# A change to a kernel

A Trainium2 kernel in raw Bass. Each change is traced through the code before it is run; then its result is given, and at the end why.

## The inputs

From the reference program:

~~~python
D_MODEL = 1024
BATCH = 1
SEQ = 256
DEPTH = 2
N_META = 16
N_A_LAYERS = DEPTH // 2
N_B_LAYERS = DEPTH - N_A_LAYERS
CONV_W = 3
N_HEADS = 8
QK_NOPE_DIM = 128
QK_ROPE_DIM = 64
V_DIM = 128
Q_RANK = 384
KV_RANK = 256
ROPE_THETA = 10000.0
Q_BLOCK = 128
N_GROUPS = 8
EXPERTS_PER_GROUP = 8
N_EXPERTS = N_GROUPS * EXPERTS_PER_GROUP
TOP_K_IN_GROUP = 2
D_EXPERT = 256
EXPERT_BLOCK = 128
NORM_EPS = 1e-6
MIX_WIDTH = 2 * D_MODEL
HEAD_DIM = 128
HGRN_WIDTH = MIX_WIDTH // 2
NSA_WIDTH = MIX_WIDTH - HGRN_WIDTH
HGRN_HEADS = HGRN_WIDTH // HEAD_DIM
NSA_HEADS = NSA_WIDTH // HEAD_DIM
NSA_KV_GROUPS = 2
NSA_HEADS_PER_GROUP = NSA_HEADS // NSA_KV_GROUPS
KV_WIDTH = NSA_KV_GROUPS * HEAD_DIM
N_BRANCHES = 3
HGRN_CHUNK = 64
CMP_BLOCK = 32
CMP_STRIDE = 16
SEL_BLOCK = 64
N_SELECT = 16
WINDOW = 512
ROPE_THETA_2 = 500000.0
ROT_DIM = HEAD_DIM // 4
FORCE_SCORE = 1e4
IN_COLS = sum(IN_SPLITS)
_drawn_inputs = setup_inputs
def setup_inputs(seed=0):
    out = dict(first_inputs(seed))
    for name, value in second_inputs(seed + 1).items():
        if name != "x":
            out[name + "_2"] = value
    return out
def setup_inputs(seed=0):
    import zlib
    import numpy as np
    out = dict(_drawn_inputs(seed))
    spreads = {}
    factors = {'kv_norm_g': 6.676,
     'ckv_norm_g': 6.503,
     'cq_norm_g': 8.0,
     'cmp_pos_k_2': 8.0,
     'cmp_b1_k_2': 64.0,
     'cmp_b1_v_2': 8.0}
    for name, (base, spread) in spreads.items():
        noise = np.random.default_rng([zlib.crc32(name.encode()), seed]).standard_normal(out[name].shape)
        drawn = base * np.exp(spread * noise) if base else spread * noise
        out[name] = __import__('jax').numpy.asarray(drawn.astype(out[name].dtype))
    for name, factor in factors.items():
        out[name] = (out[name] * factor).astype(out[name].dtype)
    return out
~~~

## The kernel

This version passes the check below. Parts that the changes do not touch are left out, as marked.

~~~python
from contextlib import ExitStack
# ... lines 2 to 7 stand in the diff
ACT = mybir.ActivationFunctionType
AX = mybir.AxisListType.X
P = 128
D = 1024
DC = D // P
META = 16
SEQ = 256
T = META + SEQ
TT = 3
TP = TT * P
HEADS = 8
# ... lines 19 to 24 stand in the diff
QUADS = NE // 4
SLOT = 32
ROUNDS = -(-T // SLOT)
QU = 12
MLA_SCALE = 192.0 ** -0.5
# ... lines 30 to 39 left out
ARENA = 30440
F_F, F_Q, F_NQ, F_KS, F_KW, F_KC, F_VC, F_HZ, F_NZ = 0, 8, 16, 24, 26, 28, 30, 32, 40
SPLITS = dict(hq=1024, hf=1024, hi=1024, hz=1024, nq=1024, kc=256, vc=256, ks=256, vs=256, kw=256, vw=256, ng=24, nz=1024)
def units_2():
    at, first = 0, {}
# ... lines 45 to 48 left out
    for name, kind, to in (("hf", "f", F_F), ("hq", "f", F_Q), ("hi", "v", 0), ("kc", "f", F_KC), ("vc", "f", F_VC),
                           ("ks", "f", F_KS), ("kw", "f", F_KW), ("nq", "f", F_NQ), ("vs", "v", 4), ("vw", "v", 5),
                           ("nz", "f", F_NZ), ("hz", "f", F_HZ)):
        for u in range(SPLITS[name] // 256):
            out.append((first[name] + 256 * u, kind, to + u * (2 if kind == "f" else 1)))
    return out, first["ng"]
COLUMNS_2, GATE_COLUMN = units_2()
UNITS_2 = [(kind, to) for _, kind, to in COLUMNS_2]
U_HF, U_HI, U_KC, U_VC, U_KS, U_KW, U_NQ, U_VS, U_VW, U_NZ, U_HZ = 0, 8, 12, 13, 14, 15, 16, 20, 21, 22, 26
FIRST = [("unit", u) for u in range(U_KC)]
JOBS = [[("unit", U_KC), ("unit", U_VC)],
        [("unit", U_KS)],
        [("unit", U_KW), ("rot", U_KS)],
        [("c1", 0), ("unit", U_NQ), ("rot", U_KW)],
        [("c1", 1), ("unit", U_NQ + 1), ("rot", U_NQ)],
# ... lines 64 to 67 left out
BEFORE_HEADS = [("unit", U_NZ), ("unit", U_NZ + 1)]
IN_HEADS = [("unit", u) for u in range(U_NZ + 2, U_HZ + 4)]
MAKES = FIRST + [m for job in JOBS for m in job] + BEFORE_HEADS + IN_HEADS
def tiles_2():
    at, out = 0, {}
    for what, n in MAKES:
        at += 2 if what == "unit" else 1
        out[what, n] = at
    return out, at
MADE, LAYER_TILES = tiles_2()
# ... lines 78 to 80 left out
VEC = dict(mix0=8, mix1=8, ffn0=8, ffn1=8, convw=24, kvg=8, ckvg=2, cqg=3, fing=8,
           pre0=8, pre1=8, post0=8, post1=8, lbl=16, on0=1, on1=1,
           b1k0=1, b1k1=1, b1v0=1, b1v1=1, posk0=32, posk1=32, posv0=32, posv1=32,
           w2k0=128, w2k1=128, w2v0=128, w2v1=128, wng0=192, wng1=192, wr0=576, wr1=576)
def offsets(table):
    at, out = 0, {}
# ... lines 87 to 91 left out
VEC_AT, VEC_N = offsets(VEC)
class Turns:
    def __init__(self, eng):
        self.eng, self.seen = eng, {}
    def next(self, sem, k=1):
        self.seen[sem.name] = self.seen.get(sem.name, 0) + k
        self.eng.wait_ge(sem, self.seen[sem.name])
class Chain(Turns):
    def __init__(self, eng, sem):
        super().__init__(eng)
        self.sem = sem
# ... lines 103 to 105 left out
        self.next(sem)
def build(nc, h_in, consts_in, vecs_in, dense, experts, out):
    with ExitStack() as ctx:
        def sb(name, shape, dt=F32):
# ... lines 110 to 118 stand in the diff
        squares = x2_flat[:, :].rearrange("p (c t) -> p c t", c=DC)
# ... lines 120 to 143 stand in the diff
                    v = v.rearrange("p (a b) -> p a b", a=shape[0])
                if len(shape) == 3:
                    v = v.rearrange("p (a b c) -> p a b c", a=shape[0], b=shape[1])
                return v
        eps_set, tokens_in, const_in = sem("eps_set"), sem("tokens_in"), sem("const_in")
        landed = [sem(f"landed{s}") for s in range(RING)]
        nrm_sq, nrm_sum, nrm_root, nrm_out = (sem(n) for n in ("nrm_sq", "nrm_sum", "nrm_root", "nrm_out"))
        dve_chain, act_chain = sem("dve_chain"), sem("act_chain")
        cv_pe, cv_c, cv_y = sem("cv_pe"), sem("cv_c"), sem("cv_y")
        pr_done, pr_add = sem("pr_done"), sem("pr_add")
        MOE = ("landed0 landed1 landed2 landed3 landed4 landed5 used lg_done xr_done xr_ready dg_ready exp_done "
               "route_ready rank_done iter_ready st_ready stw_ready stw_done prep_done xs_ready sw_ready silu_done h_ready "
               "ht_done ht_ready dn_done ya_ready yd_ready cmb_done add_done").split()
        moe_sem = [{n: sem(f"m{layer}_{n}") for n in MOE} for layer in range(2)]
        ml = {n: sem(f"mla_{n}") for n in ("a_done a_copied kr_copied pj_done pj_copied krot_done kr_ready rot_done q_ready sc_done "
                                           "mx_ready e_done p_ready pt_done pt_copied pv_done o_ready").split()}
        b2 = {n: sem(f"b2_{n}") for n in (
# ... lines 161 to 167 stand in the diff
        cv_csb, cv_z, cv_t = a(2, T), a(T + 2), a(T)
        a = Place()
        mo_n, mo_row = a(DC, TP), a(TT, D)
        mo_xs, mo_st, mo_stw, mo_sw = a(DC, P), a(TT, 4, SLOT), a(TT, 4, SLOT), a(TP)
        mo_silu, mo_h, mo_ht, mo_y = a(2 * P), a(2 * P), a(2, P), a(D)
        mo_rank, mo_w, mo_a, mo_tmp = a(TT, NE), a(TT, NE), a(TT, NE), a(TT, NE)
        r8 = [a(TT, 8) for _ in range(10)]
        r1 = [a(TT) for _ in range(10)]
        r_c, r_gt, r_n = a(1), a(ROUNDS), a(1)
        a = Place()
        ml_kv, ml_q = a(DC, T), a(DC, T)
        ml_ckv, ml_ckvn, ml_cq, ml_cqn, ml_sq = a(2, T), a(2, T), a(3, T), a(3, T), a(5, T)
        ml_kr, ml_krz, ml_rt = a(T), a(2, T), a(4, T)
        ml_kn, ml_v, ml_qn = a(HEADS, T), a(TT, D), a(HEADS, T)
        ml_qr = a(HEADS // 2, T)
        ml_e, ml_pt = [a(3 * P + T), a(3 * P + T)], [a(2 * T), a(2 * T)]
# ... lines 184 to 189 stand in the diff
        under = a.at
        b_at = a(PAIRS, P)
        b_lb, b_lbi, b_lbt, b_bl, n_gate = a(2, 8), a(2, 8), a(2, 8), a(8), a(2, 24)
        n_rt = a(2, SEQ)
        n_c1 = [a(2, NCMP), a(2, NCMP)]
# ... lines 195 to 200 stand in the diff
        a = Place(over)
        n_kc, n_vc, n_crt = a(2, NCMP), a(2, P), a(2, NCMP)
        a = Place(over + HEADS * SEQ)
        n_e = [a(2, 3 * P) for _ in range(2)]
        n_pt = [a(2, 4 * P) for _ in range(2)]
        n_st = [(a(4), a(4), a(4)) for _ in range(2)]
        n_cs, n_cmx, n_csum = a(2, HEADS * NCMP), a(2 * HEADS), a(2 * HEADS)
        assert a.at <= over + 3 * HEADS * SEQ
        def wide(v):
            return v.rearrange("p a b -> p (a b)")
        block = ctx.enter_context(nc.Block())
        @block.sync
        def _(sp):
            sp.dma_start(wide(hT[:, :, :]), h_in).then_inc(tokens_in, 16)
            sp.dma_start(consts[:, :], consts_in).then_inc(const_in, 16)
            sp.dma_start(vecs[:, :], vecs_in).then_inc(const_in, 16)
            free = [None] * RING
            n_dense = 0
            def load_dense(*uses):
                nonlocal n_dense
                for use in uses:
                    s = n_dense % RING
                    if free[s]:
                        sp.wait_ge(*free[s])
                    sp.dma_start(ring[:, s, :], dense[n_dense]).then_inc(landed[s], 16)
                    n_dense += 1
                    free[s] = use
            def load_experts(layer):
                m = moe_sem[layer]
                slots = [(n_dense + u) % RING for u in range(RING)]
                for u in range(RING):
                    if free[slots[u]]:
                        sp.wait_ge(*free[slots[u]])
                    sp.dma_start(ring[:, slots[u], :], experts[layer, 0, u]).then_inc(m[f"landed{u}"], 16)
                sp.wait_ge(m["iter_ready"], 1)
                last = sp.value_load(n_last[0:1, layer:layer + 1], min_val=QUADS - 1, max_val=QUADS * ROUNDS - 1)
                def load(i, u):
                    quad = i % QUADS if u < RING else (i + 1) % QUADS
                    sp.wait_ge(m["used"], i * QU + (u + 1))
                    sp.dma_start(ring[:, slots[u % RING], :], experts[layer, quad, (u + RING) % QU])\
                      .then_inc(m[f"landed{u % RING}"], 16)
                with sp.Fori(0, last) as i:
                    for u in range(QU):
                        load(i, u)
                for u in range(RING):
                    load(last, u)
                    free[slots[u]] = (m["used"], last * QU + (RING + u + 1))
            load_dense(*[(cv_pe, 2 * u + 2) for u in range(12)])
            load_dense(*[(pr_done, 2 * u + 2) for u in range(4)])
            load_experts(0)
            load_dense(*[(ml["a_done"], u + 1) for u in range(3)])
# ... lines 252 to 262 stand in the diff
            sp.wait_ge(stored, 16 * DC // 2)
# ... lines 264 to 270 stand in the diff
                nonlocal n_unit
                s = n_unit % RING
# ... lines 273 to 278 stand in the diff
                    m = mm(psum[:, bank, 0:w], C("ones"), sq[:, c, :], c, n)
                m.then_inc(nrm_sum, 1)
            def normed(n):
                for _ in range(n):
                    t.next(nrm_out)
                    yield
            def residual(src):
                nonlocal n_res
                for u in range(4):
                    w = unit(8, 256)
                    for half in range(2):
                        if n_res >= 2:
                            pe.wait_ge(pr_add, n_res - 1)
                        for k in range(8):
                            m = mm(psum[:, 6 + n_res % 2, 0:T], w[:, k, half * P:half * P + P], src[:, k, :], k, 8)
                        m.then_inc(pr_done, 1)
                        n_res += 1
            def conv():
                t.next(const_in, 32)
                norm_sum(squares, DC, T, 7)
                ready = normed(DC)
                for j in range(4):
                    for part in range(3):
                        w = unit(8, 256)
                        for half in range(2):
                            if j and part == 0:
                                pe.wait_ge(cv_y, 2 * (j - 1) + half + 1)
                            for k in range(8):
                                next(ready, None)
                                m = mm(psum[:, 3 * half + part, 0:T], w[:, k, half * P:half * P + P], cv_n[:, k, :], k, 8)
# ... lines 309 to 311 left out
            def moe(layer):
                s = moe_sem[layer]
                slots = [(n_unit + u) % RING for u in range(RING)]
                norm_sum(squares, DC, T, 5)
                ready = normed(DC)
                wr = V(f"wr{layer}").rearrange("p (k n) -> p k n", k=8)
                for i in range(TT):
                    for k in range(8):
                        next(ready, None)
# ... lines 321 to 334 left out
                def prep(n):
                    pe.wait_ge(s["st_ready"], n)
                    for c in range(DC):
                        for i in range(TT):
                            m = mm(flat[:, c * P:c * P + P], mo_row[:, i, c * P:c * P + P], wide(mo_st[:, i]), i, TT)
# ... lines 340 to 351 left out
                with pe.Fori(0, n) as i:
                    def weights(u):
                        pe.wait_ge(s[f"landed{u % RING}"], i * 32 + 16 * (u // RING + 1))
# ... lines 355 to 381 left out
            def mla():
                norm_sum(squares, DC, T, 5)
                ready = normed(DC)
# ... lines 385 to 390 left out
                ready = normed(DC)
# ... lines 392 to 414 left out
                ready = normed(2)
                w = unit(2, D)
                for h in range(HEADS):
# ... lines 418 to 421 left out
                    m.then_inc(ml["pj_done"], 1)
                norm_sum(ml_sq[:, 2:5], 3, T, 7)
                w = unit(2, D)
                for i in range(TT):
                    n = min(P, T - i * P)
                    for half in range(2):
# ... lines 428 to 430 left out
                        m.then_inc(ml["pj_done"], 1)
                ready = normed(3)
                w = unit(3, 512)
                for h in range(HEADS // 2):
                    b = tile()
                    for k in range(3):
                        next(ready, None)
                        m = mm(psum[:, b, 0:T], w[:, k, h * P:h * P + P], ml_cqn[:, k, :], k, 3)
                    m.then_inc(ml["pj_done"], 1)
                heads = [(h, 5) for h in range(5)] + [(h, 3) for h in range(3)]
                def queries(h, n=4):
                    nonlocal w
                    at, of = heads[h]
                    if at == 0:
                        w = unit(3, of * P)
# ... lines 446 to 448 left out
                    m.then_inc(ml["pj_done"], 1)
# ... lines 450 to 460 left out
                def scores(h):
# ... lines 462 to 464 left out
                    for i in range(TT):
                        n, keys = min(P, T - i * P), min(T, i * P + P)
                        b, at = 2 * (h % 2) + i // 2, (0, P, 0)[i]
                        o, q = psum[0:n, b, at:at + keys], slice(i * P, i * P + n)
# ... lines 469 to 497 left out
                    m.then_inc(ml["pv_done"], 1)
                t.next(ml["o_ready"], HEADS)
                residual(ml_o)
            def layer2(layer):
# ... lines 502 to 509 stand in the diff
                    if only is None:
                        if n_tile > 4:
                            pe.wait_ge(b2["pj_copied"], n_tile - 4)
                        return (n_tile - 1 - first_tile) % 4
                    pe.wait_ge(b2["pj_copied"], n_tile - 1)
                    return only
# ... lines 516 to 530 stand in the diff
                        tile(n, 0)
                        tile(n, 1)
                        return
                    if what == "rot":
                        pe.wait_ge(b2["pj_copied"], first_tile + MADE["unit", n])
                        src = b_p[0:32, UNITS_2[n][1]:UNITS_2[n][1] + 2, :]
                        m = mm(psum[0:32, bank(), :], C("rotn")[0:32, :], wide(src), 0, 1)
                    if what == "c1":
# ... lines 539 to 545 stand in the diff
                        o = psum[:, bank(), :]
                        pe.wait_ge(b2["pj_copied"], first_tile + MADE["c1", n])
                        if n == 0:
                            m = mm(o[:, 0:2 * NCMP], V(f"w2k{layer}"), wide(n_c1[0]), 0, 1)
                        else:
                            for g in range(2):
                                m = mm(o[0:NCMP, g * P:g * P + P], n_c1[1][:, g, :], V(f"w2v{layer}"), 0, 1)
                    if what == "crot":
                        o = psum[0:32, bank(), 0:2 * NCMP]
                        pe.wait_ge(b2["pj_copied"], first_tile + MADE["c2", 0])
                        m = mm(o, C("rotn")[0:32, :], wide(n_kc[0:32]), 0, 1)
# ... lines 557 to 566 stand in the diff
                    for m in JOBS[job]:
                        make(*m)
                    for part in range(2):
                        heads = range(4 * part, 4 * part + 4)
                        if job:
                            pe.wait_ge(b2["lv_at"], 18 * layer + 2 * job - (part == 0 and job < 8))
                        if job < 8:
                            t.next(b2["lv_kq"])
                        keys, queries = (b_ke, b_qe) if job < 8 else (b_k, b_p[:, F_Q:F_Q + HEADS])
                        for h in heads:
                            if job == 7:
                                m = mm(flat[:, 2048 + h * P:2048 + h * P + P], b_ke[:, h, 0:P], b_qe[:, h, P:SEQ], 0, 1)
# ... lines 579 to 585 left out
                for h in range(HEADS):
                    v = [b_v[:, h // 2, i, (h % 2) * P:(h % 2) * P + P] for i in range(2)]
# ... lines 588 to 597 left out
                def scores(h):
                    if h >= 2:
                        pe.wait_ge(b2["e_done"], HEADS * layer + h - 1)
                    for br, keys in ((0, F_KS), (1, F_KW)):
                        k = b_p[:, keys + h // 4, :]
                        for i, at, n in ((0, 0, P), (1, P, SEQ)):
                            b = 2 * (h % 2) + br
                            mm(psum[:, b, at:at + n], b_p[:, F_NQ + h, i * P:i * P + P], k[:, 0:n], 0, 2)
# ... lines 606 to 608 left out
                pe.wait_ge(b2["pj_copied"], n_tile)
                scores(0)
                scores(1)
                t.next(b2["crope_done"])
                t.next(b2["oroot"])
                for i in range(2):
                    for h in range(HEADS):
# ... lines 616 to 635 stand in the diff
                for h in range(HEADS):
                    g, n = h // 4, HEADS * layer + h
                    e, pt = n_e[h % 2], n_pt[h % 2]
                    beside(h, 0)
# ... lines 640 to 652 left out
                    if h:
                        pe.wait_ge(b2["o_n"], n)
                    o = psum[:, 6, 0:SEQ]
                    cut = slice(g * P, g * P + P)
                    mm(o, b_v[:, 4, 0, cut], pt[:, 0, 0:SEQ], 0, 6)
                    mm(o, b_v[:, 5, 0, cut], pt[:, 1, 0:SEQ], 1, 6)
                    mm(o[:, P:SEQ], b_v[:, 4, 1, cut], pt[:, 0, SEQ:SEQ + P], 2, 6)
                    mm(o[:, P:SEQ], b_v[:, 5, 1, cut], pt[:, 1, SEQ:SEQ + P], 3, 6)
# ... lines 661 to 663 left out
                for u in range(2, 4):
                    if u == 3:
                        t.next(b2["o_n"], HEADS)
                        pe.wait_ge(b2["pj_copied"], n_tile)
                    part_out(u, 0, 0, 2 * u)
                    part_out(u, 1, 0, 2 * u + 1)
                for u in range(4):
                    part_out(u, 0, 1, 2 * u)
                    part_out(u, 1, 1, 2 * u + 1)
                pe.wait_ge(b2["wo_copied"], DC * layer + 1)
# ... lines 674 to 679 left out
            layer2(0)
            layer2(1)
        @block.scalar
        def _(act):
# ... lines 684 to 689 left out
            def copy(o, i):
                return act.activation(o, i, ACT.Copy)
            def conv():
# ... lines 693 to 697 left out
                for j in range(4):
                    for half in range(2):
                        act.wait_ge(cv_pe, 6 * j + 3 + half)
                        copy(cv_csb[:, half, :], psum[:, 3 * half + 1, 0:T]).then_inc(cv_c, 1)
            def moe(layer):
# ... lines 703 to 711 left out
                for n in range(2):
                    act.wait_ge(s["dg_ready"], n + 1)
                    act.activation(wide(r8[2 + 4 * n]), wide(r8[1 + 4 * n]), ACT.Exp).then_inc(s["exp_done"], 1)
                def tokens(n):
                    act.wait_ge(s["prep_done"], n)
                    copy(wide(mo_xs), flat[:, 0:D]).then_inc(s["xs_ready"], 1)
# ... lines 718 to 720 left out
                with act.Fori(0, n) as i:
# ... lines 722 to 725 left out
                    copy(mo_sw[:, :], psum[:, 2, 0:TP]).then_inc(s["sw_ready"], 1)
                    act.wait_ge(s["used"], i * QU + 10)
                    copy(mo_y[:, 0:512], psum[:, 4, :]).then_inc(s["ya_ready"], 1)
# ... lines 729 to 734 left out
            def mla():
                norm_root(D, T, 5)
                t.next(ml["a_done"])
                for i in range(2):
                    copy(ml_ckv[:, i, :], psum[:, i, 0:T])
                    square(ml_sq[:, i, :], psum[:, i, 0:T])
                t.next(ml["a_done"])
                copy(ml_kr[:, :], psum[:, 2, 0:T]).then_inc(ml["kr_copied"], 1)
                copy(ml_cq[:, 2, :], psum[:, 3, 0:T]).then_inc(ml["a_copied"], 1)
                act.wait_ge(nrm_out, 4 * DC)
# ... lines 745 to 747 left out
                for i in range(2):
                    copy(ml_cq[:, i, :], psum[:, 4 + i, 0:T])
                    square(ml_sq[:, 2 + i, :], psum[:, 4 + i, 0:T])
                square(ml_sq[:, 4, :], ml_cq[:, 2, :])
                to = [(ml_kn[:, h, :], P, T) for h in range(HEADS)]
                to += [(ml_v[0:min(P, T - i * P), i, half * 512:half * 512 + 512], min(P, T - i * P), 512)
                       for i in range(TT) for half in range(2)]
                to += [(ml_qr[:, h, :], P, T) for h in range(HEADS // 2)]
                to += [(ml_qn[:, h, :], P, T) for h in range(HEADS)]
                n_out = 0
                def copy_next(only=None):
                    nonlocal n_out
                    o, rows, w = to[n_out]
                    t.next(ml["pj_done"])
                    copy(o, psum[0:rows, n_out % 4 if only is None else only, 0:w]).then_inc(ml["pj_copied"], 1)
                    n_out += 1
                def exps(h):
                    _, least, total = ml_st[h % 2]
# ... lines 766 to 772 left out
                for k in range(21):
                    if k == HEADS:
                        act.wait_ge(nrm_out, 4 * DC + 2)
# ... lines 776 to 779 left out
                for h in range(HEADS):
                    t.next(ml["pt_done"])
                    pt, b = ml_pt[h % 2], 4 + h % 2
                    copy(pt[:, 0:2 * T - P], psum[:, b, 0:2 * T - P]).then_inc(ml["pt_copied"], 1)
                    n = T - 2 * P
                    copy(pt[0:n, 2 * T - P:2 * T - P + n], psum[0:n, b, 2 * T - P:2 * T - P + n]).then_inc(ml["pt_copied"], 1)
# ... lines 786 to 790 left out
                    copy(ml_o[:, h, :], psum[:, 6, 0:T]).then_inc(ml["o_ready"], 1)
            n_tile = 0
            def land(what, n, layer, halves=(0, 1), only=None):
                nonlocal n_tile
                for half in halves if what == "unit" else (0,):
                    b = (n_tile - LAYER_TILES * layer) % 4 if only is None else only
                    t.next(b2["pj_done"])
# ... lines 798 to 804 stand in the diff
                            t.next(b2["rope_done"])
                        m = copy(wide(n_rt[0:32]), psum[0:32, b, :])
                    if what == "c1":
                        m = act.activation(wide(n_c1[n]), psum[:, b, 0:2 * NCMP], ACT.Silu, bias=V(f"b1{'kv'[n]}{layer}"))
                    if what == "c2":
                        if n == 0:
                            m = copy(wide(n_kc), psum[:, b, 0:2 * NCMP])
                        else:
                            m = copy(wide(n_vc[0:NCMP]), psum[0:NCMP, b, 0:2 * P])
                    if what == "crot":
                        m = copy(wide(n_crt[0:32]), psum[0:32, b, 0:2 * NCMP])
                    m.then_inc(b2["pj_copied"], 1)
            def layer2(layer):
                for c in range(DC):
# ... lines 819 to 828 stand in the diff
                for m in FIRST[4:8]:
                    land(*m, layer)
                t.next(b2["lin_ready"])
                act.activation(wide(b_g), wide(b_g), ACT.Ln).then_inc(b2["ln_done"], 1)
# ... lines 833 to 835 left out
                act.activation(wide(n_gate), psum[:, 4, 0:48], ACT.Sigmoid).then_inc(b2["gate_ready"], 1)
                half_d = [b_d[:, part * D:part * D + D] for part in range(2)]
# ... lines 838 to 850 left out
                copy(wide(b_ke), flat[:, 2048:4096]).then_inc(b2["o_copied"], 1)
                land(*BEFORE_HEADS[1], layer)
                t.next(b2["osum"])
                t.link(act.activation(wide(b_qe), flat[:, 2048:4096], ACT.Ln, scale=1.0 / P, bias=eps[:, :]))
                act.activation(wide(b_qe), wide(b_qe), ACT.Exp, scale=-0.5).then_inc(b2["oroot"], 1)
                def exps(h):
                    _, least, total = n_st[h % 2]
# ... lines 858 to 866 left out
                act.activation(wide(n_cs), wide(n_cs), ACT.Exp).then_inc(b2["ce_done"], 1)
                exps(1)
                for h in range(HEADS):
# ... lines 870 to 872 left out
                    t.next(b2["pt_done"])
                    copy(pt[:, 0, 0:3 * P], psum[:, 4, 0:3 * P]).then_inc(b2["pta_copied"], 1)
                    copy(pt[0:NCMP, 0, 3 * P:4 * P], psum[0:NCMP, 4, 3 * P:4 * P]).then_inc(b2["pta_copied"], 1)
                    if h + 2 < HEADS:
# ... lines 877 to 882 stand in the diff
                    copy(b_p[:, c, :], psum[:, c, 0:SEQ]).then_inc(b2["wo_copied"], 1)
                norm_root(D, SEQ, 0)
            conv()
            moe(0)
            mla()
            moe(1)
            norm_root(D, SEQ, 0)
# ... lines 890 to 895 stand in the diff
            t = Chain(v, dve_chain)
            def norm(x, n, w, outs):
                t.next(nrm_root)
                t.link(v.reciprocal(root[:, 0:w], root[:, 0:w]))
                for o, gain, signal in outs:
                    for c in range(n):
                        v.scalar_tensor_tensor(o[:, c, 0:w], x[:, c, :], gain[:, c:c + 1], root[:, 0:w], ALU.mult, ALU.mult)\
                         .then_inc(signal, 1)
                    t.next(signal, n)
# ... lines 905 to 912 left out
            def rep(a, n):
                return a.unsqueeze(len(a.shape)).to_broadcast([*a.shape, n])
            def rep_mid(a, n):
                return a.unsqueeze(1).to_broadcast([a.shape[0], n, a.shape[1]])
# ... lines 917 to 920 left out
            def conv():
# ... lines 922 to 925 left out
                norm(hT[:, :, :], DC, T, [(cv_n, V("mix0"), nrm_out)])
                cw = V("convw").rearrange("p (k c) -> p k c", k=3)
                for j in range(4):
                    for half in range(2):
                        c = 2 * j + half
                        t.next(cv_c)
                        v.wait_ge(cv_pe, 6 * j + 5 + half)
                        tt(cv_z[:, 2:T + 2], cv_csb[:, half, :], psum[:, 3 * half + 2, 0:T], ALU.mult)
# ... lines 934 to 936 left out
                        tt(cv_yt[:, c, :], cv_t, psum[:, 3 * half, 0:T], ALU.mult, cv_y)
                residual()
            def moe(layer):
                s = moe_sem[layer]
                t.link(v.memset(mo_n[:, :, T:TP], 0.0))
                norm(hT[:, :, :], DC, T, [(mo_n, V(f"ffn{layer}"), nrm_out)])
# ... lines 943 to 951 left out
                tt(r8[1], lg[:, :, 0:8], rep(gmax, 8), ALU.subtract, s["dg_ready"])
# ... lines 953 to 959 left out
                part = flat_tmp.rearrange("p (t g e) -> p t g e", t=TT, g=G)
                tt(part, lg[:, :, 8:72].rearrange("p t (g e) -> p t g e", g=G), rep(grp, 8), ALU.mult)
                red(r8[4], part.rearrange("p t g e -> p t e g"), ALU.add)
                red(r1[3], r8[4], ALU.max)
                tt(r8[5], r8[4], rep(r1[3], 8), ALU.subtract, s["dg_ready"])
# ... lines 965 to 1014 left out
                with v.Fori(0, n) as i:
# ... lines 1016 to 1025 left out
                    v.tensor_copy(wide(mo_ht), psum[:, 3, 0:256]).then_inc(s["ht_ready"], 1)
# ... lines 1027 to 1039 left out
            def mla():
# ... lines 1041 to 1044 left out
                norm(hT[:, :, :], DC, T, [(ml_kv, V("kvg"), nrm_out), (ml_q, V("mix1"), nrm_out)])
                norm(ml_ckv, 2, T, [(ml_ckvn, V("ckvg"), nrm_out)])
# ... lines 1047 to 1050 left out
                norm(ml_cq, 3, T, [(ml_cqn, V("cqg"), nrm_out)])
                t.next(ml["rot_done"])
                rope(ml_qr, psum[:, 4:8, 0:T], rep_mid(C("cosm"), 4), rep_mid(C("sinm"), 4), ml_rt, ml["q_ready"])
                def maxima(h):
                    mx, least, _ = ml_st[h % 2]
# ... lines 1056 to 1064 left out
                for h in range(HEADS):
                    e, (_, _, total) = ml_e[h % 2], ml_st[h % 2]
# ... lines 1067 to 1075 left out
            def bounds():
                lg = V("lbl").rearrange("p (l c) -> p l c", l=2)
                tt(b_bl, lg[:, 0], lg[:, 1], ALU.max)
                tt(b_lbt, lg, rep_mid(b_bl, 2), ALU.subtract, b2["lb_d"])
# ... lines 1080 to 1083 left out
                tt(b_lb[:, 0], b_lbt[:, 0], b_lbt[:, 0], ALU.subtract)
                tt(b_lb[:, 1], b_lbt[:, 0], b_lbt[:, 1], ALU.add)
                tt(b_lb[:, 1], b_lb[:, 1], b_lbt[:, 0], ALU.subtract)
                ts(b_lb, b_lb, 0.0, ALU.max)
                ts(b_lbi, b_lb, -1.0, ALU.mult, 1.0, ALU.add)
            def layer2(layer):
                made = LAYER_TILES * layer
                def landed_by(what, n):
                    v.wait_ge(b2["pj_copied"], made + MADE[what, n])
                norm(x2, DC, SEQ, [(b_n, V(f"pre{layer}"), nrm_out)])
                t.link(v.memset(wide(b_at), 0.0), b2["lin_ready"])
                t.next(b2["sig_done"])
                tt(b_g, b_g, rep(b_lbi[:, layer], SEQ), ALU.mult)
                tt(b_g, b_g, rep(b_lb[:, layer], SEQ), ALU.add)
                ts(b_g, b_g, LN_LEAST, ALU.max, sem=b2["lin_ready"])
                tt(b_k, b_k, rep(b_lbi[:, layer], SEQ), ALU.mult)
                t.next(b2["ln_done"])
                for h in range(HEADS):
                    m = v.tensor_tensor_scan(b_b[:, h, :], C("reset"), b_g[:, h, :], 0.0, ALU.mult, ALU.add)
                t.link(m)
                q = b_p[:, F_Q:F_Q + HEADS, :]
                landed_by("unit", 7)
                masks = C("lev").rearrange("p (j t) -> p j t", j=7).bitcast(U32)
                def decay(job, part):
                    b, d = wide(b_b[:, 4 * part:4 * part + 4, :]), b_d[:, part * D:part * D + D]
                    if job < len(LEVELS):
# ... lines 1110 to 1112 left out
                        tt(d.rearrange("p (k n) -> p k n", n=n), x, ref, ALU.subtract, b2["lv_d"])
                        return
                    end = CHUNK - 1
                    if job == 6:
                        x = b.rearrange("p (k c n) -> p k c n", c=2, n=CHUNK)
                        o = d.rearrange("p (k c n) -> p k c n", c=2, n=CHUNK)
                        tt(o[:, :, 0], x[:, :, 0], x[:, :, 0, end:].to_broadcast([P, PAIRS // 2, CHUNK]), ALU.subtract)
# ... lines 1120 to 1124 left out
                    tt(o[:, :, 0], x[:, :, 0], rep(b_bl[:, 0:4], CHUNK), ALU.subtract)
                    tt(o[:, :, 1], x[:, :, 1], x[:, :, 1, end:].to_broadcast([P, 4, CHUNK]), ALU.subtract)
                    t.link(v.tensor_copy(o[:, :, 2], x[:, :, 2]))
                    tt(o[:, :, 3], x[:, :, 3], x[:, :, 2, end:].to_broadcast([P, 4, CHUNK]), ALU.add, b2["lv_d"])
                def gather(job):
                    for part in range(2):
                        t.next(b2["lv_mm"])
                        if job == 7:
                            at = 2048 + part * 4 * P
                            t.link(v.tensor_copy(wide(b_ax[:, 4 * part:4 * part + 4, :]), flat[:, at:at + 4 * P]), b2["lv_at"])
                            continue
                        mask = masks[:, job, :] if job < 7 else C("ident").bitcast(U32)
                        at = 2048 + part * D
                        t.link(v.copy_predicated(b_at[:, 8 * part:8 * part + 8, :], rep_mid(mask, 8),
                                                 flat[:, at:at + D].rearrange("p (k t) -> p k t", k=8)), b2["lv_at"])
                def rope_unit(u):
                    landed_by("rot", u)
                    x = b_p[0:32, UNITS_2[u][1]:UNITS_2[u][1] + 2, :]
                    rope(x, n_rt[0:32], rep_mid(C("cosn")[0:32, :], 2), rep_mid(C("sinn")[0:32, :], 2), n_rt[0:32], b2["rope_done"])
                def positions(kv):
                    landed_by("unit", (U_KC, U_VC)[kv])
                    x = b_p[:, (F_KC, F_VC)[kv]:(F_KC, F_VC)[kv] + 2, :]
                    pos = V(f"pos{'kv'[kv]}{layer}").rearrange("p (l o) -> p l o", l=2)
                    for part in range(2):
                        src = x[:, :, 16 * part:16 * part + 16 * NCMP].rearrange("p g (n l) -> p l g n", l=16)
                        at = pos[:, part].unsqueeze(2).unsqueeze(3).to_broadcast([P, 16, 2, NCMP])
                        m = v.tensor_tensor(n_kp[kv][:, 16 * part:16 * part + 16], src, at, ALU.add)
                    t.link(m, b2["kp_ready"])
                for job in range(9):
# ... lines 1154 to 1158 left out
                    for what, n in JOBS[job - 1] if job else []:
                        if what == "rot":
                            rope_unit(n)
                        if what == "crot":
# ... lines 1163 to 1167 left out
                    if job < 8:
                        cut = (slice(0, SEQ), slice(0, SEQ)) if job < 7 else (slice(0, P), slice(P, SEQ))
# ... lines 1170 to 1177 left out
                def maxima(h):
                    mx, least, _ = n_st[h % 2]
# ... lines 1180 to 1207 left out
                gates = n_gate.rearrange("p i (h b) -> p i h b", b=3)
# ... lines 1209 to 1214 left out
                    tt(tile, tile, psum[:, 6, 0:SEQ], ALU.mult, b2["o_n"])
# ... lines 1216 to 1242 left out
                for c in range(DC):
                    t.next(dve_chain)
                    v.tensor_tensor(x2[:, c, :], x2[:, c, :], y[:, c, :], ALU.add).then_inc(b2["x_new"], 1)
# ... lines 1246 to 1275 left out
    def rotation(half, heads=1):
# ... lines 1277 to 1282 left out
    def tables(theta, dim, at, heads=1):
# ... lines 1284 to 1294 left out
def laid_out(x):
# ... lines 1296 to 1301 left out
    def unit(a):
        a = rows(a)
        return np.pad(a, ((0, 0), (0, UNIT - a.shape[1])))
# ... lines 1305 to 1318 left out
    vecs = np.concatenate([v[k].reshape(P, n) for k, n in VEC.items()], axis=1)
    w = x["conv_w_in"][0]
    dense = [unit(w[:, part * D + 256 * j:part * D + 256 * j + 256]) for j in range(4) for part in range(3)]
# ... lines 1322 to 1331 left out
        for what, n in MAKES:
# ... lines 1333 to 1341 left out
    both = np.stack([gate, up], axis=5).transpose(0, 1, 3, 4, 2, 5, 6).reshape(2, QUADS, 8, P, UNIT)
# ... lines 1343 to 1357 left out
~~~

## The check

Each version is built for the chip and then run in the instruction-level simulator with its race detector on. The run must end, and the outputs must be finite and agree with the reference within bounds. A version can fail by a data race, a semaphore race, a deadlock, NaN or inf, wrong values, a read of memory that it has not written, or a refusal by the build. The simulator fills memory that was never written with NaN and refuses most reads of bytes that still belong to an earlier tile.

## Change 1, to the kernel above

~~~diff
--- before.py
+++ after.py
@@ -2,6 +2,7 @@
 import concourse.bass as bass
 from concourse import mybir
 F32 = mybir.dt.float32
+F32R = mybir.dt.float32r
 I32 = mybir.dt.int32
 U32 = mybir.dt.uint32
 ALU = mybir.AluOpType
@@ -19,6 +20,7 @@
 EPS = 1e-6
 UNIT = 2048
 RING = 6
+PAIRS_OF_SLOTS = RING // 2
 G = 8
 EG = 8
 NE = G * EG
@@ -110,9 +112,13 @@
             return ctx.enter_context(nc.sbuf_tensor(name, shape, dt))
         def sem(name):
             return ctx.enter_context(nc.semaphore(name))
-        ring = sb("ring", [P, RING, UNIT])
+        def sb_both(name, shape, split=None):
+            with nc.sbuf_tensor(name + "_parts", split or shape, F32R) as parts:
+                pass
+            return sb(name, shape), parts
+        ring, ring_parts = sb_both("ring", [P, RING, UNIT])
         consts = sb("consts", [P, CONST_N])
-        vecs = sb("vecs", [P, VEC_N])
+        vecs, vecs_parts = sb_both("vecs", [P, VEC_N])
         hT = sb("hT", [P, DC, T])
         x2_flat = sb("x2", [P, DC * T])
         x2 = x2_flat[:, 0:DC * SEQ].rearrange("p (c t) -> p c t", c=DC)
@@ -120,24 +126,25 @@
         root = sb("root", [P, T])
         eps = sb("eps", [P, 1])
         n_iter = sb("n_iter", [P, 2], I32)
+        wng_hi = sb("wng_hi", [P, VEC["wng0"]], F32R)
         n_last = sb("n_last", [P, 2], I32)
-        arena = sb("arena", [P, ARENA])
+        arena, arena_parts = sb_both("arena", [P, ARENA], [P, (DC + 48 + 12) * SEQ])
         psum = ctx.enter_context(nc.psum_tensor("banks", [P, 8, 512], F32))
         flat = psum[:, :, :].rearrange("p b n -> p (b n)")
         def C(name):
             a, n = CONST_AT[name]
             return consts[:, a:a + n]
-        def V(name):
+        def V(name, of=vecs):
             a, n = VEC_AT[name]
-            return vecs[:, a:a + n]
+            return of[:, a:a + n]
         class Place:
-            def __init__(self, at=0):
-                self.at = at
+            def __init__(self, at=0, of=None):
+                self.at, self.of = at, arena if of is None else of
             def __call__(self, *shape):
                 n = 1
                 for k in shape:
                     n *= k
-                v = arena[:, self.at:self.at + n]
+                v = self.of[:, self.at:self.at + n]
                 self.at += n
                 assert self.at <= ARENA, self.at
                 if len(shape) == 2:
@@ -161,7 +168,7 @@
             "lb_d lb_e pj_done pj_copied ng_done gate_ready sig_done lin_ready ln_done lv_d lv_e lv_kq lv_mm lv_at "
             "av_done o_copied osq osum oroot o_h rope_done kp_ready crope_done csc_done cs_ready ce_done "
             "sc_done mx_ready e_done p_ready pt_done pta_copied ptb_copied pv_done o_n "
-            "wo_done wo_copied x_new").split()}
+            "wo_done wo_copied x_new landed0 landed1 landed2 w_hi w_ready n_hi n_lo oh_hi oh_lo on_hi on_lo").split()}
         stored = sem("stored")
         a = Place()
         cv_n, cv_yt = a(DC, T), a(DC, T)
@@ -184,6 +191,7 @@
         ml_st = [(a(TT), a(TT), a(TT)) for _ in range(2)]
         ml_o = a(HEADS, T)
         a = Place()
+        b_at_0 = a.at
         b_n, b_p, b_v = a(DC, SEQ), a(48, SEQ), a(6, 2, SEQ)
         over = a.at
         b_g, b_k, b_b, b_ke, b_qe = (a(HEADS, SEQ) for _ in range(5))
@@ -195,6 +203,11 @@
         b_d = hT[:, :, :].rearrange("p c t -> p (c t)")[:, 0:HEADS * SEQ]
         ax = VEC_AT["wr0"][0]
         b_ax = vecs[:, ax:ax + HEADS * P].rearrange("p (h t) -> p h t", h=HEADS)
+        a = Place(b_at_0, arena_parts)
+        n_parts, p_parts, v_parts = a(DC, SEQ), a(48, SEQ), a(12, SEQ)
+        b_ns = [p_parts[:, F_F:F_F + DC, :], n_parts]
+        b_ohs = [p_parts[:, F_Q:F_Q + HEADS, :], p_parts[:, F_HZ:F_HZ + HEADS, :]]
+        b_ons = [v_parts[:, 0:HEADS, :], p_parts[:, F_NZ:F_NZ + HEADS, :]]
         a = Place(over)
         n_kp = [a(32, 2, NCMP), a(32, 2, NCMP)]
         assert a.at <= over + HEADS * SEQ
@@ -252,11 +265,21 @@
             load_dense(*[(ml["pj_done"], n) for n in (8, 14, 18, 23, 26)])
             load_dense(*[(pr_done, 8 + 2 * u + 2) for u in range(4)])
             load_experts(1)
+            n_2 = 0
+            def load_2(use):
+                nonlocal n_2
+                slot = n_2 % PAIRS_OF_SLOTS
+                sp.wait_ge(*free[slot])
+                sp.dma_start(ring[:, slot, :], dense[n_dense + n_2]).then_inc(b2[f"landed{slot}"], 16)
+                n_2 += 1
+                free[slot] = use
             for layer in range(2):
                 for what, n in MAKES:
-                    made = (b2["pj_done"], LAYER_TILES * layer + MADE[what, n])
-                    load_dense(*{"unit": [made], "c1": [made, made]}.get(what, []))
-                load_dense(*[(b2["wo_done"], 16 * layer + 2 * u + 2) for u in range(8)])
+                    if what in ("unit", "c1"):
+                        for _ in range(1 if what == "unit" else 2):
+                            load_2((b2["pj_done"], LAYER_TILES * layer + MADE[what, n]))
+                for u in range(8):
+                    load_2((b2["wo_done"], 16 * layer + 2 * u + 2))
             for c in range(0, DC, 2):
                 sp.wait_ge(b2["x_new"], 2 * DC + c + 2)
                 sp.dma_start(out[:, c * SEQ:(c + 2) * SEQ], wide(x2[:, c:c + 2, :])).then_inc(stored, 16)
@@ -264,7 +287,7 @@
         @block.tensor
         def _(pe):
             t = Turns(pe)
-            n_unit, n_res, n_tile = 0, 0, 0
+            n_unit, n_res, n_tile, n_2, n_split = 0, 0, 0, 0, 0
             def mm(o, lhsT, rhs, k, n):
                 return pe.matmul(o, lhsT, rhs, start=(k == 0), stop=(k == n - 1))
             def unit(a, b):
@@ -273,6 +296,20 @@
                 n_unit += 1
                 pe.wait_ge(landed[s], 16 * ((n_unit - 1) // RING + 1))
                 return ring[:, s, 0:a * b].rearrange("p (a b) -> p a b", a=a)
+            def mm3(o, lhsT, rhs, k, n):
+                pe.matmul(o, lhsT[0], rhs[0], start=(k == 0), stop=False)
+                pe.matmul(o, lhsT[0], rhs[1], start=False, stop=False)
+                return pe.matmul(o, lhsT[1], rhs[0], start=False, stop=(k == n - 1))
+            def unit_2(a, b):
+                nonlocal n_2
+                slot, n_2 = n_2 % PAIRS_OF_SLOTS, n_2 + 1
+                pe.wait_ge(b2[f"landed{slot}"], 16 * ((n_2 - 1) // PAIRS_OF_SLOTS + 1))
+                return ring[:, slot, 0:a * b].rearrange("p (a b) -> p a b", a=a)
+            def split_unit():
+                nonlocal n_2, n_split
+                slot, n_2, n_split = n_2 % PAIRS_OF_SLOTS, n_2 + 1, n_split + 1
+                pe.wait_ge(b2["w_ready"], n_split)
+                return [ring_parts[:, x, :].rearrange("p (a b) -> p a b", a=8) for x in (PAIRS_OF_SLOTS + slot, slot)]
             def norm_sum(sq, n, w, bank):
                 for c in range(n):
                     t.next(nrm_sq)
@@ -502,8 +539,14 @@
                 nonlocal n_tile
                 first_tile = n_tile
                 norm_sum(b_qe, DC, SEQ, 7)
-                ready = normed(DC)
+                fresh = [True] * DC
                 w = None
+                def both(views, index):
+                    return [x[index] for x in views]
+                def normed_2(k):
+                    if fresh[k]:
+                        t.next(b2["n_lo"])
+                        fresh[k] = False
                 def bank(only=None):
                     nonlocal n_tile
                     n_tile += 1
@@ -516,15 +559,16 @@
                 def tile(u, half, only=None):
                     nonlocal w
                     if half == 0:
-                        w = unit(8, 256)
+                        w = split_unit()
                     o = psum[:, bank(only), 0:SEQ]
                     cut = slice(half * P, half * P + P)
                     for k in range(8):
-                        next(ready, None)
+                        normed_2(k)
+                        every = (slice(None), k, slice(None))
                         if UNITS_2[u][0] == "v":
-                            m = mm(o, b_n[:, k, cut], w[:, k, :], k, 8)
+                            m = mm3(o, both(b_ns, (slice(None), k, cut)), both(w, every), k, 8)
                         else:
-                            m = mm(o, w[:, k, cut], b_n[:, k, :], k, 8)
+                            m = mm3(o, both(w, (slice(None), k, cut)), both(b_ns, every), k, 8)
                     m.then_inc(b2["pj_done"], 1)
                 def make(what, n):
                     if what == "unit":
@@ -539,7 +583,7 @@
                         o = psum[:, bank(), 0:2 * NCMP]
                         t.next(b2["kp_ready"])
                         for part in range(2):
-                            v = unit(16, P)
+                            v = unit_2(16, P)
                             for k in range(16):
                                 m = mm(o, v[:, k, :], wide(n_kp[n][:, 16 * part + k]), 16 * part + k, 32)
                     if what == "c2":
@@ -557,10 +601,11 @@
                     m.then_inc(b2["pj_done"], 1)
                 for m in FIRST:
                     make(*m)
-                wng = V(f"wng{layer}").rearrange("p (k n) -> p k n", k=8)
+                wng = [x.rearrange("p (k n) -> p k n", k=8) for x in (wng_hi[:, :], V(f"wng{layer}", vecs_parts))]
                 for i in range(2):
                     for k in range(8):
-                        m = mm(psum[:, 4, i * 24:i * 24 + 24], b_n[:, k, i * P:i * P + P], wng[:, k, :], k, 8)
+                        m = mm3(psum[:, 4, i * 24:i * 24 + 24], both(b_ns, (slice(None), k, slice(i * P, i * P + P))),
+                                both(wng, (slice(None), k, slice(None))), k, 8)
                 m.then_inc(b2["ng_done"], 1)
                 t.next(b2["gate_ready"])
                 for job in range(9):
@@ -616,20 +661,22 @@
                         at = (i * HEADS + h) * NCMP
                         m = mm(psum[:, 6, at:at + NCMP], b_p[:, F_NQ + h, i * P:i * P + P], n_kc[:, h // 4, :], 0, 1)
                 m.then_inc(b2["csc_done"], 1)
-                def part_out(u, half, part, b):
+                def part_out(u, half, source, b):
                     nonlocal w
                     if half == 0:
-                        w = unit(8, 256)
+                        w = split_unit()
                     for k in range(8):
-                        m = mm(psum[:, b, 0:SEQ], w[:, k, half * P:half * P + P], b_p[:, F_HZ + 8 * part + k, :],
-                               8 * part + k, 16)
+                        if source and u == half == 0:
+                            t.next(b2["on_lo"])
+                        m = mm3(psum[:, b, 0:SEQ], both(w, (slice(None), k, slice(half * P, half * P + P))),
+                                both((b_ohs, b_ons)[source], (slice(None), k, slice(None))), 8 * source + k, 16)
                     m.then_inc(b2["wo_done"], 1)
                 def beside(h, half):
                     if h < len(IN_HEADS):
                         tile(IN_HEADS[h][1], half, 7)
                     elif half:
                         if h == len(IN_HEADS):
-                            t.next(b2["o_h"], 4)
+                            t.next(b2["oh_lo"], 4)
                         u = h - len(IN_HEADS)
                         part_out(u, 0, 0, 2 * u)
                         part_out(u, 1, 0, 2 * u + 1)
@@ -798,7 +845,7 @@
                     n_tile += 1
                     if what == "unit":
                         kind, to = UNITS_2[n]
-                        o = b_v[:, to, half, :] if kind == "v" else b_p[:, to + half, :]
+                        o = b_v[:, to, half, :] if kind == "v" else (b_ke if n < U_HF + 4 else b_p)[:, to + half, :]
                         m = act.activation(o, psum[:, b, 0:SEQ], ACT.Silu if n >= U_NZ else ACT.Copy)
                     if what == "rot":
                         if n != U_KS:
@@ -819,10 +866,13 @@
                     t.next(b2["x_new"])
                     square(b_qe[:, c, :], x2[:, c, :])
                 norm_root(D, SEQ, 7)
+                for c in range(DC):
+                    t.next(nrm_out)
+                    copy(b_ns[0][:, c, :], b_n[:, c, :]).then_inc(b2["n_hi"], 1)
                 for m in FIRST[:4]:
                     land(*m, layer)
                 t.next(b2["lin_ready"])
-                f = wide(b_p[:, F_F:F_F + HEADS, :])
+                f = wide(b_ke)
                 act.wait_ge(b2["pj_copied"], LAYER_TILES * layer + 8)
                 act.activation(wide(b_g), f, ACT.Sigmoid)
                 act.activation(wide(b_k), f, ACT.Sigmoid, scale=-1.0).then_inc(b2["sig_done"], 1)
@@ -877,6 +927,12 @@
                         exps(h + 2)
                     if h < len(IN_HEADS):
                         land(*IN_HEADS[h], layer, halves=(1,), only=7)
+                    if 3 <= h < 7:
+                        t.next(b2["o_h"])
+                        at = slice(2 * (h - 3), 2 * (h - 3) + 2)
+                        copy(b_ohs[0][:, at, :], b_p[:, F_HZ + at.start:F_HZ + at.stop, :]).then_inc(b2["oh_hi"], 1)
+                    t.next(b2["o_n"])
+                    copy(b_ons[0][:, h, :], b_p[:, F_NZ + h, :]).then_inc(b2["on_hi"], 1)
                 for c in range(DC):
                     act.wait_ge(b2["wo_done"], 16 * layer + DC + c + 1)
                     square(b_qe[:, c, :], psum[:, c, 0:SEQ])
@@ -890,6 +946,52 @@
             t.next(b2["lb_d"])
             act.activation(wide(b_lbt), wide(b_lbt), ACT.Exp).then_inc(b2["lb_e"], 1)
             layer2(0)
+            layer2(1)
+        @block.gpsimd
+        def _(gp):
+            t = Turns(gp)
+            n_2 = 0
+            def lower(lo, whole, hi):
+                return gp.tensor_tensor(lo, whole, hi, ALU.subtract)
+            def split_unit():
+                nonlocal n_2
+                slot, n_2 = n_2 % PAIRS_OF_SLOTS, n_2 + 1
+                gp.wait_ge(b2[f"landed{slot}"], 16 * ((n_2 - 1) // PAIRS_OF_SLOTS + 1))
+                whole, hi = ring[:, slot, :], ring_parts[:, PAIRS_OF_SLOTS + slot, :]
+                gp.tensor_copy(hi, whole).then_inc(b2["w_hi"], 1)
+                t.next(b2["w_hi"])
+                lower(ring_parts[:, slot, :], whole, hi).then_inc(b2["w_ready"], 1)
+            def layer2(layer):
+                nonlocal n_2
+                t.next(b2["x_new"], DC if layer else 1)
+                gates, hi = V(f"wng{layer}"), wng_hi[:, :]
+                gp.tensor_copy(hi, gates).then_inc(b2["w_hi"], 1)
+                t.next(b2["w_hi"])
+                lower(V(f"wng{layer}", vecs_parts), gates, hi)
+                units = 0
+                for what, n in MAKES:
+                    if what == "c1":
+                        n_2 += 2
+                    if what == "unit" and n < U_NZ + 4:
+                        split_unit()
+                        units += 1
+                        if units == 2:
+                            for c in range(DC):
+                                t.next(b2["n_hi"])
+                                lower(b_ns[1][:, c, :], b_n[:, c, :], b_ns[0][:, c, :]).then_inc(b2["n_lo"], 1)
+                for h in range(HEADS):
+                    if 3 <= h < 7:
+                        t.next(b2["oh_hi"])
+                        at = slice(2 * (h - 3), 2 * (h - 3) + 2)
+                        lower(b_ohs[1][:, at, :], b_p[:, F_HZ + at.start:F_HZ + at.stop, :], b_ohs[0][:, at, :])\
+                            .then_inc(b2["oh_lo"], 1)
+                    split_unit()
+                    t.next(b2["on_hi"])
+                    lower(b_ons[1][:, h, :], b_p[:, F_NZ + h, :], b_ons[0][:, h, :]).then_inc(b2["on_lo"], 1)
+                for _ in range(4):
+                    split_unit()
+            layer2(0)
+            t.next(b2["x_new"], DC - 1)
             layer2(1)
         @block.vector
         def _(v):
~~~

### Trace

1. Hunks in order.
- Header: adds `F32R` and `PAIRS_OF_SLOTS` = 3.
- `sb_both`: opens and closes a float32r tensor, then allocates the F32 one, for `ring`, `vecs` and `arena`.
- `wng_hi`: 192 new columns, 768 bytes per partition. `V` and `Place` take a base.
- Semaphores: `landed0..2, w_hi, w_ready, n_hi, n_lo, oh_hi, oh_lo, on_hi, on_lo`.
- Views: `b_ns` (F_F rows and `b_n`), `b_ohs` (F_Q and F_HZ rows), `b_ons` (`b_v` rows 0-7 and F_NZ rows).
- SP: `load_2` uses slots 0..2 for layer 2.
- PE: `mm3`, `unit_2`, `split_unit`; tiles, gates and `part_out` use the halves, and `ready = normed(DC)` gives way to waits on `n_lo`.
- ACT: hf lands in `b_ke`; new copies make the high halves.
- GpSimd: a new block makes the low halves.

2. Space and addresses. `arena_parts` is 68*256 = 17408 columns, inside 30440. The views end at 8+48+12 = 68 rows, so they fit, and both allocations begin where the closed one began if the allocator returns freed space. The growth is small and `CONST_N` is not printed, so no total is formed.

3. Operands. Each `mm3` multiplies float32r by float32r into fp32 PSUM. Its flags are start on the first product of k=0 and stop on the third product of the last k. Source 0 of `part_out` runs k = 0..7 and source 1 runs 8..15 of 16, so the group starts once and stops once. GpSimd touches only SBUF. The Trainium skill gives no further float32r width rule that these shapes break.

4. Do slots 3..5 still hold experts when GpSimd first writes them? Dense loads number 12+4+3+5+4 = 28, and 28 % 6 = 4, so expert u=5 sits in slot 3, freed at `used` >= last*12+12. Slot 0 is freed at last*12+9. The landed wait alone would therefore not cover slot 3. But `t.next(b2["x_new"], DC if layer else 1)` stands first on GpSimd, and the first x_new follows the final norm, whose sum runs on PE after the experts. That wait covers it.

5. Slot reuse. Unit 0 lands in slot 0, its high half goes to slot 3, and `pj_done` >= 2 frees slot 0 for unit 3. GpSimd rewrites slot 3 only after `landed0` >= 32, which follows that `pj_done`. A c1 job takes two units on SP and two on PE, and GpSimd skips with `n_2 += 2`. The MAKES loop on GpSimd splits units below 26. Eight splits in the heads give units 26..29 and wo 0..3, and four more give wo 4..7. The counts agree with PE.

6. The low-half writes in place. `gp.tensor_copy(hi, whole).then_inc(b2["w_hi"], 1)` is waited on before `lower`. The `lower` for wng has no increment, but later GpSimd work with `w_ready` completes on every core only after each core's earlier share, and PE reads wng after twelve such units. The x_new totals on GpSimd are 1, 8, 16, matching eight initial increments and eight per layer.

7. The high half of the normed input. What orders ACT's read of `b_n`? The new lines are `t.next(nrm_out)` and `copy(b_ns[0][:, c, :], b_n[:, c, :]).then_inc(b2["n_hi"], 1)`. `next` computes `self.seen.get(sem.name, 0) + k`, so the threshold is ACT's own count, not the semaphore's value.

8. What has ACT counted on nrm_out before? In mla ACT writes `act.wait_ge(nrm_out, 4 * DC)` and `act.wait_ge(nrm_out, 4 * DC + 2)`. These are direct waits and leave `seen` alone. No printed ACT line before layer2 calls `t.next(nrm_out)`. Some ACT lines (684-689, 693-697, 703-711 and others) are left out and could in principle advance it; the absolute constants argue against that.

9. Real values. DVE increments nrm_out 8 in conv, 8 in moe(0), 16 in mla (ml_kv and ml_q), 2 for `ml_ckvn`, 3 for `ml_cqn`, 8 in moe(1): 45. The constant 4*DC = 32 = 8+8+16 confirms this count. At layer2(0) the first `norm(x2, DC, SEQ, [(b_n, V(f"pre{layer}"), nrm_out)])` raises it to 46..53. ACT's waits are for >= 1, 2, ..., 8. All hold at once; the c=3 trip asks for 4 where 49 is needed, and the c=7 trip asks for 8 where 53 is needed.

10. Is there another order? Just before, ACT runs `norm_root(D, SEQ, 7)`, which signals nrm_root. DVE starts its norm only after that with a reciprocal, then writes `b_n[c]`. ACT's copy of c=0 follows its own root directly. The later ACT wait on `lin_ready` stands after all eight copies. The removed PE wait `normed(DC)` cannot help either, as it sat on another engine. So ACT reads `b_n` while DVE writes the same bytes with nothing between them.

11. What would be read? `b_n` lies at arena offset 0, where moe(1) kept `mo_n`, so the bytes are written and finite, but stale. GpSimd then subtracts the stale high half from `b_n`. It waits only for n_hi, which no longer proves that DVE has written, so its in-place `lower(b_ns[1][:, c, :], b_n[:, c, :], ...)` also conflicts with DVE's write. In layer 1 ACT waits for 9..16, again below the real 54..61.

12. hf in `b_ke`. Index `to + half` runs 0..7. In layer 1 ACT has waited for eight x_new before these landings, and sigmoid reads `wide(b_ke)` before DVE passes `sig_done`. This holds.

13. Heads. ACT h=3..6 takes four o_h, GpSimd gives four oh_lo, and PE at h=6 waits for 4. GpSimd needs `on_hi` 5 and o_h 4 by then; wo 0 is split at h=4. PE's h=7 needs wo 1, split at h=5. No cycle appears in the printed lines; the DVE order around o_h is partly left out. The on_lo waits number eight, at u = half = 0 of source 1. The F_Q rows are past their last reader, the job 8 scores.

14. Weighing. The slot pairing, the unit counts and the head handshakes hold. The wait of step 9 is met early on any schedule, so ACT's read of `b_n` is unordered with DVE's write, and the race detector should meet that before any comparison of values. Wrong values would follow second. The residual doubt is an unseen ACT line that advances its nrm_out count. The forecast is a data race on `b_n` at the start of layer2(0).

Verdict before the run: it fails with a data race (chance of passing: 12 in 100).

### Result

The version failed with a data race.

~~~text
RaceCondition: Single-core race (core 0)
WRITE(arena) without proper synchronization with prior op WRITE(arena_parts) which is Pool instruction #12, but this WRITE is only synchronized with Pool instructions through #4.
Prior Instruction I-8308 :  PL TensorTensor wait:S[b2_n_hi]>=1 out=[dt.float32r@arena_parts_set:[[17408, 128], [1, 256]]] in=[dt.float32@arena_set:[[30440, 128], [1, 256]], dt.float32r@arena_parts_set+2048:[[17408, 128], [1, 256]]] op=AluOpType.subtract  update:S[b2_n_lo]++1
Current Instruction I-9570 : DVE TensorScalarPtr wait:S[dve_chain]>=159 out=[dt.float32@arena_set:[[30440, 128], [1, 256]]] in=[dt.float32@x2_set:[[2176, 128], [1, 256]], dt.float32@vecs_set+77:[[2307, 128], [1, 1]], dt.float32@root_set:[[272, 128], [1, 256]]] op0=AluOpType.mult reverse0=False op1=AluOpType.mult reverse1=False apply_transpose=False is_tensor_scalar_addr=False is_scalar_tensor_tensor=True is_tensor_tensor_scan=False negate_second_output=False  update:S[nrm_out]++1
~~~

## Trying a fix

Steps 7 to 10 found this fault. The DVE write I-9570 reads `vecs` at +77, the first `pre0` gain, so it fills `b_n` row 0. Pool's I-8308, released by `b2_n_hi` >= 1 alone, already wrote that row. ACT must wait for 46 to 53, then 54 to 61.

~~~diff
--- before.py
+++ after.py
@@ -868,5 +868,5 @@
                 norm_root(D, SEQ, 7)
                 for c in range(DC):
-                    t.next(nrm_out)
+                    act.wait_ge(nrm_out, (5 + layer) * DC + 5 + c + 1)
                     copy(b_ns[0][:, c, :], b_n[:, c, :]).then_inc(b2["n_hi"], 1)
                 for m in FIRST[:4]:
~~~

The threshold is 45 + 8 * layer + c + 1, the count that the removed PE waits reached in the passing kernel. ACT then reads each `b_n` row after its DVE write, and `n_hi` carries that order to Pool. No new cycle arises, since DVE's norm needs only the root. The base assumes that the left-out lines add nothing to `nrm_out`, though the old PE waits support it. A second fault around `o_h`, `o_n` or the float32r views could still show. Chance of passing: 77 in 100.

The patched version passed the check.

The pass confirms that the old count was the fault and that 46 to 53, then 54 to 61, are neither unreachable nor too low to order the accesses; the patched version was not run on a chip. The patch cures the fault and gives up nothing of the change. The base of 45 is the sum over the printed norms and assumes that the left-out lines add nothing to `nrm_out`. The `o_h` and `o_n` handshakes were not tested alone.

## Why change 1 failed

`next` builds its threshold from the waiting engine's own count, `self.seen.get(sem.name, 0) + k`, and the printed direct waits such as `act.wait_ge(nrm_out, 4 * DC)` leave that count alone. A wait for at least a count orders only the increments up to that count.

In the passing kernel PE read `b_n` behind `normed(DC)`, on the engine that had counted every earlier norm. The rule is in the code. A chip would be harmed (not run): engines synchronise only through semaphores, as the Trainium skill's architecture page states.

The trace in hindsight. The forecast was right, and steps 7 to 11 decided it; step 11 names the Pool write that the message reports.

Step 14 is false in "the race detector should meet that", said of ACT's read against DVE's write: the reported pair is Pool's write I-8308 and DVE's write I-9570. Step 13 is false in "GpSimd needs `on_hi` 5": the fourth oh_lo comes at h=6, after the `on_hi` waits for h=0..5, which is 6.

Step 8 rested on left-out ACT lines, and the first result settles that doubt for layer 0. Step 9's 45 and step 11's 54..61 assume that no unseen norm adds to nrm_out; the patched version builds its waits on these counts and passes, which supports both.

To carry over. When a wait on a shared counting semaphore is added on another engine through a helper that counts per engine, compare that engine's own count with the total increments already made; a late joiner's wait can pass at once.
